# A change to a kernel

A Trainium2 kernel in Tile. Each change is traced through the code before it is run; then its result is given, and at the end why.

## The inputs

From the reference program:

~~~python
D_MODEL = 1024
BATCH = 1
SEQ = 128
DEPTH = 2
DEC_BATCH = 1
DEC_SEQ = 1024
PAST_LEN = 256
GRID_W = 64
N_EV = (DEPTH + 1) // 2
N_OD = DEPTH // 2
D_FF = 4 * D_MODEL
ALPHA = (2.0 * DEPTH) ** 0.25
BETA = (8.0 * DEPTH) ** -0.25
LN_EPS = 1e-5
RMS_EPS = 1e-6
Q_BLOCK = 128
ROPE_THETA = 10000.0
HY_DIM = D_MODEL // 2
HY_ORDER = 2
HY_SHORT = 3
HY_BANDS = 16
HY_EMB = 2 * HY_BANDS + 1
HY_FILT_HID = 64
HY_DECAY_MIN = 3.0
HY_DECAY_MAX = 15.0
MLA_HEADS = 8
MLA_NOPE = 64
MLA_ROPE = 32
MLA_V = 64
MLA_Q_RANK = 256
MLA_KV_RANK = 128
CV_DIM = D_MODEL // 2
CV_WIDTH = 31
GQA_HEADS = 8
GQA_KV_HEADS = 2
GQA_HD = 64
EV_SPLITS = (3 * HY_DIM, 3 * HY_DIM + MLA_Q_RANK, 3 * HY_DIM + MLA_Q_RANK + MLA_KV_RANK)
EV_IN = EV_SPLITS[2] + MLA_ROPE
EV_OUT = HY_DIM + MLA_HEADS * MLA_V
OD_SPLITS = (2 * CV_DIM, 2 * CV_DIM + GQA_HEADS * GQA_HD, 2 * CV_DIM + (GQA_HEADS + GQA_KV_HEADS) * GQA_HD)
OD_IN = OD_SPLITS[2] + GQA_KV_HEADS * GQA_HD
~~~

The reference program's inputs, by name, type and shape:

~~~text
x_prompt: float32 [1, 128, 1024]
x_sample: float32 [1, 1024, 1024]
cache_mla_ckv: float32 [1, 1, 256, 128]
cache_mla_krope: float32 [1, 1, 256, 32]
cache_gqa_k: float32 [1, 1, 256, 2, 64]
cache_gqa_v: float32 [1, 1, 256, 2, 64]
c: float32 [1, 1024]
c_ctx: float32 [1024]
ev_w_in: float32 [1, 1024, 1952]
hy_conv_w: float32 [1, 3, 1536]
hy_conv_b: float32 [1, 1536]
hy_filt_w1: float32 [1, 33, 64]
hy_filt_b1: float32 [1, 64]
hy_filt_w2: float32 [1, 64, 64]
hy_filt_b2: float32 [1, 64]
hy_filt_w3: float32 [1, 64, 2048]
hy_sin_freq: float32 [1, 64]
hy_decay: float32 [1, 2048]
hy_skip: float32 [1, 2, 512]
mla_q_norm_g: float32 [1, 256]
mla_w_uq: float32 [1, 256, 768]
mla_kv_norm_g: float32 [1, 128]
mla_w_ukv: float32 [1, 128, 1024]
ev_w_out: float32 [1, 1024, 1024]
od_w_in: float32 [1, 1024, 1792]
cv_dw_w: float32 [1, 31, 512]
cv_dw_b: float32 [1, 512]
cv_ln_g: float32 [1, 512]
cv_ln_b: float32 [1, 512]
gqa_q_norm_g: float32 [1, 64]
gqa_k_norm_g: float32 [1, 64]
od_w_out: float32 [1, 1024, 1024]
ada_w: float32 [2, 1024, 6144]
ada_b: float32 [2, 6144]
ln_g: float32 [2, 2, 1024]
ln_b: float32 [2, 2, 1024]
mlp_w1: float32 [2, 1024, 4096]
mlp_b1: float32 [2, 4096]
mlp_w2: float32 [2, 4096, 1024]
mlp_b2: float32 [2, 1024]
~~~

## The kernel

This version passes the check below. Parts that the changes do not touch are left out, as marked.

~~~python
import math
from collections import deque
from itertools import chain
import numpy as np
import concourse.bass as bass
import concourse.tile as tile
from concourse import mybir
from concourse.masks import make_identity
F32 = mybir.dt.float32
F32R = mybir.dt.float32r
AF = mybir.ActivationFunctionType
ALU = mybir.AluOpType
AX = mybir.AxisListType
D = 1024
NS = 1024
NP = 128
NT = NS + NP
# ... lines 18 to 20 left out
CW = 31
# ... lines 22 to 26 left out
GQA_SCALE = 64.0 ** -0.5
CHUNKS = ((0, 384), (384, 384), (768, 256))
# ... lines 29 to 43 stand in the diff
def _round_r(x):
    b = np.ascontiguousarray(x, np.float32).view(np.uint32).astype(np.uint64)
    b = (b + 0x7FF + ((b >> 12) & 1)) & 0xFFFFF000
    return b.astype(np.uint32).view(np.float32)
def _hl(x64):
    h = _round_r(x64.astype(np.float32))
    low = _round_r((x64 - h.astype(np.float64)).astype(np.float32))
    return h, low
# ... lines 52 to 60 left out
def constants():
# ... lines 62 to 71 left out
    for cs, fn in enumerate((np.cos, np.sin)):
        for r in range(2):
            for i in range(12):
                k = reps[r] if i < 8 else partners[r]
                ti = tl[i] if i < 8 else tl[i - 4]
                m = fn(np.pi * (2 * k[None, :] + 1) * ti[:, None] / 2048.0)
                fd[cs, r, :, i, 0], fd[cs, r, :, i, 1] = _hl(m)
# ... lines 79 to 88 stand in the diff
        for ab, sgn in enumerate((1.0, -1.0)):
            for par in range(2):
                for j in range(2):
                    tt = 2 * (128 * j + p) + par
# ... lines 93 to 97 left out
        h, low = _hl(row)
        zr[0, q], zr[1, q], zr[2, q] = h, h, low
        def ca(tt, sgn):
# ... lines 101 to 112 stand in the diff
    pi = np.zeros((128, 2, 2, 128), np.float32)
    for cs, fn in enumerate((np.cos, np.sin)):
        pd[:, cs, 0], pd[:, cs, 1] = _hl(fn(th))
        pi[:, cs, 0], pi[:, cs, 1] = _hl(fn(th.T) / 128.0)
    c["pdft"] = pd
    c["pinv"] = pi
    def rope(r):
        n = np.arange(NS)
        inv = 10000.0 ** (-np.arange(0, r, 2, dtype=np.float64) / r)
# ... lines 122 to 137 left out
    cond = np.stack([f["c"][0], f["c_ctx"]], 0)
# ... lines 139 to 182 left out
OUTS = {
    "y": (NT, D),
    "o_ckv": (NP, 128),
    "o_kr": (NP, 32),
# ... lines 187 to 207 stand in the diff
    def r(self, n=None, o=0):
# ... lines 209 to 292 stand in the diff
    def free(self):
        for b in self.bufs:
            b.free()
class Ring:
    def __init__(self, bufs, n):
        self.bufs, self.i = bufs, -1
        self.views = [(b, n * j) for b in bufs for j in range(b.n // n)]
    def get(self):
        self.i = (self.i + 1) % len(self.views)
        return self.views[self.i]
    def free(self):
        for b in self.bufs:
            b.free()
class Banks:
    def __init__(self, ap):
        self.ap, self.clock = ap, 0
        self.time = [0] * 8
    def get(self, k=1, among=range(8)):
        best = None
        for i in range(0, 9 - k):
            ts = self.time[i : i + k]
            if None in ts or i not in among or i + k - 1 not in among:
                continue
            if best is None or max(ts) < best[0]:
                best = (max(ts), i)
        if best is None:
            raise RuntimeError("no banks")
        for i in range(best[1], best[1] + k):
            self.time[i] = None
        return Bank(self, best[1], k)
    def put(self, b):
        for i in range(b.i, b.i + b.k):
            self.clock += 1
            self.time[i] = self.clock
class Bank:
    def __init__(self, banks, i, k):
        self.banks, self.i, self.k = banks, i, k
    def __call__(self, n=512, j=0, o=0, p=slice(None)):
        return self.banks.ap[p, self.i + j, o : o + n]
    def wide(self, n):
        return self.banks.ap[:, self.i : self.i + self.k].rearrange("p a b -> p (a b)")[:, :n]
    def view(self, n):
        return self.banks.ap[:, self.i : self.i + self.k, :n]
# ... lines 336 to 347 stand in the diff
        nc.vector.memset(self.ones, 1.0)
        self.small = cp.tile([128, 256], F32, name="small")
        self.small_i = 0
# ... lines 351 to 359 stand in the diff
        self.tt(low.r(n)[p], src, h.r(n)[p], ALU.subtract, eng=eng)
        return h, low
# ... lines 362 to 367 left out
    def ld(self, out, in_):
        self.nc.sync.dma_start(out=out, in_=in_)
    def load(self, ap, n, top=False):
        b = self.fa(n, top)
        out = b.f(n)
        if len(ap.shape) == 3:
            out = out.rearrange("p (a b) -> p a b", a=ap.shape[1])
        self.ld(out, ap)
        return b
    def load_split(self, ap, n):
        raw = self.load(ap, n)
        out = self.split(raw.f(n), n)
        raw.free()
        return out
    def misc(self, n, name):
        return self.cp.tile([128, n], F32, name=name)
    def mm(self, out, lhsT, rhs, start, stop):
        self.nc.tensor.matmul(out, lhsT, rhs, start=start, stop=stop)
    def mm3(self, out, lh, ll, rh, rl, start, stop):
        self.mm(out, lh, rh, start, False)
        self.mm(out, lh, rl, False, False)
        self.mm(out, ll, rh, False, stop)
    def tr(self, out, in_):
        self.nc.tensor.transpose(out, in_, self.ident)
    def tt(self, out, a, b, op, eng=None):
        (eng or self.nc.vector).tensor_tensor(out=out, in0=a, in1=b, op=op)
    def ts(self, out, a, s1, op0, s2=None, op1=None, eng=None):
        kw = {} if op1 is None else dict(op1=op1)
        (eng or self.nc.vector).tensor_scalar(out=out, in0=a, scalar1=s1, scalar2=s2, op0=op0, **kw)
    def stt(self, out, a, s, b, op0, op1):
        self.nc.vector.scalar_tensor_tensor(out=out, in0=a, scalar=s, in1=b, op0=op0, op1=op1)
    def act(self, out, in_, func, **kw):
        self.nc.scalar.activation(out=out, in_=in_, func=func, **kw)
    def cpy(self, out, in_):
        self.nc.scalar.copy(out=out, in_=in_)
# ... lines 403 to 405 left out
        self.ts(e, mean, eps, ALU.add, eng=g)
        self.tt(out, e, self.nhalf[:, :n], ALU.pow, eng=g)
    def spare(self, n=None):
        while self.later and n != 0:
            if next(self.later[0], self) is self:
                self.later.popleft()
            elif n is not None:
                n -= 1
    def ada_setup(self):
        nc, A = self.nc, self.A
# ... lines 416 to 418 left out
        self.act(e, c, AF.Exp, scale=-1.0)
# ... lines 420 to 427 left out
        nc, A = self.nc, self.A
# ... lines 429 to 433 left out
        bank = self.bk.get()
        for hf in range(2):
# ... lines 436 to 450 left out
        src = b2().rearrange("p (b i r) -> p i b r", b=4, i=4)[:, :, :, 0:2]
# ... lines 452 to 458 left out
        for _ in self.ada_steps(l, g):
            pass
    def mcol(self, l, q, f, cond):
        return self.modT[l][:, 2 * q + f // 4, f % 4, cond : cond + 1]
# ... lines 463 to 469 left out
    def bcast(self, ap, n):
        b = self.fa(n)
        self.ld(b.f(n), ap.to_broadcast([128, n]))
# ... lines 473 to 495 stand in the diff
            self.tr(bank(128, o=128 * j), xs[j])
        if f % 4 == 0:
            H.bufs.append(self.ra(3072))
        hh, hl = (H.bufs[-1].r(384, 768 * (f % 4) + 384 * i) for i in range(2))
        t = self.fa(384)
        for cond, (a, b) in enumerate(((0, 384),) if c < 2 else ((0, 256), (256, 384))):
            sc, sh = self.mcol(l, 3 * s + 1, f, cond), self.mcol(l, 3 * s, f, cond)
# ... lines 503 to 508 left out
    def h_chunk(self, l, s, c, xt):
        H = Chunk()
# ... lines 511 to 524 left out
        wh, wl = self.load_split(wap, 1024)
# ... lines 526 to 534 left out
        nc, A = self.nc, self.A
# ... lines 536 to 538 left out
        w2 = self.load_rows(A["fw2"], 128)
        cols = self.misc(3, "fcol")
        self.ld(cols, A["fcol"])
        src, wt, kk = z, w1, 33
# ... lines 543 to 573 left out
        nc, A = self.nc, self.A
# ... lines 575 to 590 left out
        ab = {}
# ... lines 592 to 676 left out
    def inproj_hyena(self, H):
        nc, A = self.nc, self.A
# ... lines 679 to 682 left out
        for t in range(12):
# ... lines 684 to 701 left out
            if t < 4:
                nc.gpsimd.memset(y.f(2, 1025), 0.0)
                self.Z.append(y)
# ... lines 705 to 712 stand in the diff
        for j in range(9):
            bank = self.bk.get()
            for k in range(8):
                hh, hl = (v[:, 128 * (j % 3) : 128 * (j % 3) + 128] for v in H[k][j // 3])
                self.mm3(bank(w), hh, hl, W[k][0].r(w), W[k][1].r(w), k == 0, k == 7)
            evac(j, bank)
# ... lines 719 to 747 stand in the diff
            pts = []
            for ct in ct2:
                z = self.Z[ct]
# ... lines 751 to 772 left out
            s3 = self.ra(256)
            nc.vector.tensor_copy(out=s3.r(256)[0:3], in_=b(256)[0:3])
            b.free()
            for x in pts:
# ... lines 777 to 784 stand in the diff
                self.ld(sp.f().rearrange("p (a b) -> p a b", a=4), self.spec[n][q, :, :, 256 * hf : 256 * hf + 256])
                bs = []
                for ab in range(2):
                    src = ab if ke else 1 - ab
                    b = self.bk.get()
                    for par in range(2):
# ... lines 791 to 802 stand in the diff
                    self.cpy(ob.f(256, 256 * i), bs[i](256, o=256))
                for i in range(2):
                    self.tt(abx.f(256, 256 * i), bs[i](256), ob.f(256, 256 * i), ALU.add)
                    self.tt(abp.f(256, 256 * i), bs[i](256), ob.f(256, 256 * i), ALU.subtract)
# ... lines 807 to 876 stand in the diff
            for b, nm in ((pd, "pdft"), (pi, "pinv")):
                g.dma_start(out=b.r(), in_=A[nm].rearrange("p c s k -> p (c s k)"))
            b = self.bk.get()
            for ct in range(4):
# ... lines 881 to 883 left out
            cs = []
# ... lines 885 to 891 left out
            hr, hi = sp.f(512), sp.f(512, 512)
# ... lines 893 to 915 left out
            for ct in range(4):
                self.tr(b(128, o=128 * ct), yt.f(128, 128 * ct))
            yt.free()
            for ct in range(4):
                self.hy_gate(n, ct, 1027, 128, b(128, o=128 * ct), skip)
# ... lines 921 to 941 stand in the diff
            self.ld(self.yd[0][ct][:, 0:1024], z.f(1024, 1))
            self.ld(self.yd[0][ct][:, 1024:1152], z.f(128, 1027))
            z.free()
    def hy_gate(self, n, ct, o, w, y, skip):
        x = self.load(self.xd[4 * n + ct][:, o : o + w], w)
        t = self.fa(w)
        z = self.Z[ct].f(w, o)
        self.stt(t.f(w), z, skip[:, 4 * n + ct : 4 * n + ct + 1], y, ALU.mult, ALU.add)
# ... lines 950 to 1016 stand in the diff
            g.memset(h.f(KEYS_ALL)[96:97], 1.0)
        pads = [self.fa(96) for _ in range(2)]
        for p in pads:
            g.memset(p.f(96)[:, 0:64], 0.0)
        def put_ck(bank, n, o):
            self.cpy(ck[0].r(n, o), bank(n))
            self.tt(ck[1].r(n, o), bank(n), ck[0].r(n, o), ALU.subtract)
            bank.free()
        def put_kr(bank, n, o):
            for i, (h, low) in enumerate(self.K):
                hs, ls = h.r(n, o)[64:96], low.r(n, o)[64:96]
                self.cpy(hs, bank(n)[64:96])
                self.tt(ls, bank(n)[64:96], hs, ALU.subtract)
            bank.free()
        b, b2 = self.bk.get(), self.bk.get()
        for j in range(2):
            self.tr(b(128, o=128 * j), cckv.f(128, 128 * j))
            nc.vector.tensor_copy(out=pads[j].f(32, 64), in_=ckr.f(32, 32 * j))
            self.tr(b2(128, o=128 * j)[0:96], pads[j].f(96))
        put_ck(b, 256, 0)
        put_kr(b2, 256, 0)
# ... lines 1038 to 1056 stand in the diff
            b = self.bk.get(1, MISCB)
            self.mm3(b(n), wh.r(128, 128 * pr), wl.r(128, 128 * pr), ck[0].r(n, o), ck[1].r(n, o), True, True)
            for i in range(2):
                h, low = self.K[2 * (pr % 2) + i]
                src = b(n)[64 * i : 64 * i + 64]
# ... lines 1062 to 1064 left out
    def mla_values(self, gr, ck, wkv):
        wh, wl = wkv
# ... lines 1067 to 1081 left out
        for _ in range(2):
# ... lines 1083 to 1195 left out
        for _ in prep(units[0], qs):
# ... lines 1197 to 1274 left out
        for pair in self.K:
# ... lines 1276 to 1290 left out
        self.tt(x.f(), x.f(), lg.f(), ALU.mult, eng=nc.gpsimd)
        self.tt(x.f(), x.f(), lb.f(), ALU.add, eng=nc.gpsimd)
        return x
    def out_proj(self, l, xsrc):
        nc, A = self.nc, self.A
        W = [self.load_split(A["w_out"][l, k], 1024) for k in range(8)]
# ... lines 1297 to 1328 left out
        for h, low in W:
# ... lines 1330 to 1334 left out
    def stream(self, raws, parts, eng=None):
        def get(ap, a=1):
            b, o = raws.get()
            raw = b.f(1024, o)
            self.ld(raw.rearrange("p (a n) -> p a n", a=a) if a > 1 else raw, ap)
            h, low = (b.r(1024, o) for b, o in (parts.get(), parts.get()))
            self.cpy(h, raw)
            self.tt(low, raw, h, ALU.subtract, eng=eng)
            return h, low
        return get
    def mlp(self, l, h2, dst, work):
        nc, A = self.nc, self.A
        b1 = self.misc(32, f"b1_{l}")
# ... lines 1348 to 1361 left out
        parts = Ring([self.ra(3072) for _ in range(3)], 1024)
        weights = self.stream(raws, parts)
        nxt = h2
# ... lines 1365 to 1370 stand in the diff
                for k in range(8):
                    self.mm3(bank(384), wh[:, 128 * k : 128 * k + 128], wl[:, 128 * k : 128 * k + 128], *h2[k], k == 0, k == 7)
                if ff % 4 == 0:
                    hid.append(self.ra(3072))
# ... lines 1375 to 1385 left out
            nxt = Chunk()
# ... lines 1387 to 1389 left out
            for s in range(2):
# ... lines 1391 to 1393 left out
                for fp in range(16):
                    wh, wl = weights(A["w2"][l, 2 * fp : 2 * fp + 2, :, 512 * s : 512 * s + 512].rearrange("a p n -> p a n"), 2)
# ... lines 1396 to 1404 left out
                        work(c, 1 + s, ff)
# ... lines 1406 to 1411 stand in the diff
                    t = self.fa(512)
                    self.tt(t.f(), banks[jj](), gate.f(512, 512 * s), ALU.mult)
                    banks[jj].free()
# ... lines 1415 to 1423 left out
            for b in (lg, lb, gs, gp):
                if b is not None:
                    b.free()
# ... lines 1427 to 1432 stand in the diff
        half = self.misc(4 * (CW + 3), "dwhalf")
# ... lines 1434 to 1440 left out
    def inproj_conv(self, H, chunks, lo, hi, rate, last, ahead=()):
        A = self.A
# ... lines 1443 to 1446 left out
        nxt = fetch(0)
        for i in range(4):
            buf, ws = self.conv_in[i], nxt
# ... lines 1450 to 1474 left out
        n, buf, out, o = hi - lo, self.conv_in[i], self.conv_out[i].f(hi - lo, lo), (CW + 3) * i
# ... lines 1476 to 1532 left out
        out, per = Chunk(), 3072 // (2 * n)
# ... lines 1534 to 1544 left out
        nc, A = self.nc, self.A
        g = nc.gpsimd
        rope = self.load(A["ropeg"].rearrange("p s j d -> p (s j d)"), 1024)
# ... lines 1548 to 1618 left out
        def tile(i, j, h, w):
            n = 256 if i else 512
            bank = self.bk.get()
            for k in range(8):
                hh, hl = (v[:, 128 * (j % 3) : 128 * (j % 3) + 128] for v in h[k])
                self.mm3(bank(n), hh, hl, *w[k], k == 0, k == 7)
            evac(i, j, bank)
# ... lines 1626 to 1647 left out
    def gqa(self, QT, K, V):
# ... lines 1649 to 1671 left out
        def kviews(pr, i):
            k1, k2 = K[pr // 2]
            full = lambda o, n: k1.r(n, o)
# ... lines 1675 to 1682 left out
        for pair in K:
            for b in pair:
                b.free()
    def run(self):
        nc, A = self.nc, self.A
        self.yd = [self.dram.tile([8, 128, NT], F32, name=f"yd{l}") for l in range(2)]
        self.ada_setup()
        self.ada_group(0, 0)
# ... lines 1691 to 1697 stand in the diff
        rope = self.load(A["ropem"].rearrange("p s j d -> p (s j d)"), 512)
        def evac(j, bank):
            sq, uu = self.fa(256), self.fa(480)
# ... lines 1701 to 1721 left out
            self.ld(UU[j], uu.f(480))
            uu.free()
# ... lines 1724 to 1738 stand in the diff
        x2 = self.x2 = self.dram.tile([NT, D], F32, name="x2")
        H1 = [Chunk() for _ in range(3)]
# ... lines 1741 to 1745 left out
        def work(c, part, i):
            if c and part == 0:
                next(ada, None)
            if c == 2 and part == 2 and i >= 8:
                next(aside, None)
# ... lines 1751 to 1760 stand in the diff
            tile(1, j, H1[j // 3], wkv)
            self.spare(CONV_RATE[2])
        wkv.free()
# ... lines 1764 to 1770 left out
        def rest():
            for j in range(6, 9):
                tile(0, j, H1[2], wq)
                yield
            done()
            wq.free()
# ... lines 1777 to 1782 stand in the diff
        self.conv_ln()
        self.mark("conv norm")
# ... lines 1785 to 1801 stand in the diff
        tc.tile_pool(name="psum", bufs=1, space=bass.MemoryType.PSUM) as pp,
# ... lines 1803 to 1809 stand in the diff
        return k
# ... lines 1811 to 1816 left out
    A = {k: nc.dram_tensor(k, v.shape, mybir.dt.from_np(v.dtype), kind="ExternalInput").ap() for k, v in arrays.items()}
    for k, s in OUTS.items():
        A[k] = nc.dram_tensor(k, s, F32, kind="ExternalOutput").ap()
# ... lines 1820 to 1831 left out
~~~

## The check

Each version is built for the chip and then run in the instruction-level simulator with its race detector on. The run must end, and the outputs must be finite and agree with the reference within bounds. A version can fail by a data race, a semaphore race, a deadlock, NaN or inf, wrong values, a read of memory that it has not written, or a refusal by the build. The simulator fills memory that was never written with NaN and refuses most reads of bytes that still belong to an earlier tile. Tile gives a tile its slot at its first write; tiles of one tag take their slots in the order in which the code first writes them, while other ready work may be reordered; a deadlock over slots is found when the kernel is built.

## Change 1, to the kernel above

~~~diff
--- before.py
+++ after.py
@@ -29,15 +29,14 @@
 KEYS = PAST + NS
 KEYS_ALL = KEYS + NP
 BLOCK = 3072
-BLOCKS = 16
-CELL = 16
-SETTINGS = (((300, 1.0), (2000, 1.0), 0.5, 0.3, 5.0), ((100, 0.5), (2000, 1.0), 0.5, 0.5, 5.0))
+BLOCKS = 32
+SLACK = 300
+KEEP = 4
 POOL_TAPS = 9
 LAG = 2
-ZT = 4
-WEAVE = "iiffff"
-ADA_RATE = 2, 4, 4, 4
+ADA_RATE = 2
 GSUB = 1
+MOST = 99, 99
 CONV_RATE = 16, 16, 8, 8
 MAXB, STB, PVB, MISCB = (0, 1), (2, 3, 4), (5, 6), (7,)
 UW = 1156
@@ -79,10 +78,9 @@
     c["fdft"] = fd
     p = np.arange(128)
     zf = np.zeros((4, 128, 2, 2, 2, 2, 128), np.float32)
-    zi = np.zeros((4, 128, 4, 2, 256), np.float32)
-    zm = np.zeros((128, 4, 2, 2), np.float32)
+    zi = np.zeros((4, 128, 2, 1026), np.float32)
     zr = np.zeros((3, 4, 128), np.float32)
-    te = 2 * np.arange(257)
+    te = 2 * np.arange(258)
     to = 2 * np.arange(256) + 1
     for q in range(4):
         k = kt[q]
@@ -101,12 +99,10 @@
             a = np.pi * (2 * k[:, None] + 1) * tt[None, :] / 2048.0
             return (np.cos(a) + sgn * np.sin(a)) / 2048.0
         sp = 1.0 if q < 2 else -1.0
-        for gi, m in enumerate((ca(te, sp), ca(te[:256], -sp), ca(to, sp), ca(to, -sp))):
-            zi[gi, :, q, 0], zi[gi, :, q, 1] = _hl(m[:, :256])
-        zm[:, q, 0, 0], zm[:, q, 1, 0] = _hl(ca(te, sp)[:, 256])
+        full = np.concatenate([ca(te, sp), ca(to, sp), ca(to, -sp), ca(te[:256], -sp)], 1)
+        zi[q, :, 0], zi[q, :, 1] = _hl(full)
     c["zfwd"] = zf
     c["zinv"] = zi
-    c["zmid"] = zm
     c["zrow"] = zr
     th = np.pi * (2 * p[None, :] + 1) * p[:, None] / 256.0
     pd = np.zeros((128, 2, 2, 128), np.float32)
@@ -187,21 +183,9 @@
     "o_k": (NP, 128),
     "o_v": (NP, 128),
 }
-class Void:
-    shape = ()
-    count = 0
-    def __getattr__(self, name):
-        return self
-    def __getitem__(self, key):
-        return self
-    def __call__(self, *args, **kw):
-        Void.count += 1
-        return self
-    def __iter__(self):
-        return iter((self, self))
 class Buf:
-    def __init__(self, arena, k, off, n, ap):
-        self.arena, self.k, self.off, self.n, self.ap = arena, k, off, n, ap
+    def __init__(self, arena, block, off, n, ap):
+        self.arena, self.block, self.off, self.n, self.ap = arena, block, off, n, ap
     def f(self, n=None, o=0):
         n = self.n - o if n is None else n
         return self.ap[:, self.off + o : self.off + o + n]
@@ -209,84 +193,83 @@
         return self.f(n, o).bitcast(F32R)
     def free(self):
         self.arena.release(self)
-class Recorder:
-    def __init__(self):
-        self.log = []
-    def alloc(self, n, kind):
-        self.log.append([-(-n // CELL) * CELL, kind, Void.count, 1 << 30])
-        return Buf(self, len(self.log) - 1, 0, n, Void())
+class Arena:
+    def __init__(self, pool):
+        self.pool, self.clock = pool, 0
+        self.kind = [None] * BLOCKS
+        self.tile = [None] * BLOCKS
+        self.holes = [[(0, BLOCK, 0)] for _ in range(BLOCKS)]
+        self.used = self.peak = 0
+        self.most = {"f": BLOCKS, "r": BLOCKS}
+    def _empty(self, b):
+        return sum(h[1] - h[0] for h in self.holes[b]) == BLOCK
+    def _window(self, hs, n, top):
+        best, k = None, 0
+        while k < len(hs):
+            e = k
+            while e + 1 < len(hs) and hs[e + 1][0] == hs[e][1]:
+                e += 1
+            length = hs[e][1] - hs[k][0]
+            if length >= n:
+                if top:
+                    cand = ((0, length, max(h[2] for h in hs[k : e + 1])), hs[e][1] - n)
+                    if best is None or cand < best:
+                        best = cand
+                else:
+                    for i in range(k, e + 1):
+                        tot, age = 0, 0
+                        for j in range(i, e + 1):
+                            tot += hs[j][1] - hs[j][0]
+                            age = max(age, hs[j][2])
+                            if tot >= n:
+                                old = age <= self.clock - SLACK
+                                score = (0, length, age) if old else (1, age, length)
+                                if best is None or score < best[0]:
+                                    best = (score, hs[i][0])
+                                break
+            k = e + 1
+        return best
+    def alloc(self, n, kind, top=False):
+        n = -(-n // 16) * 16
+        best = None
+        in_use = sum(self.kind[b] == kind and not self._empty(b) for b in range(BLOCKS))
+        for b in range(BLOCKS):
+            if self.kind[b] == kind and (in_use < self.most[kind] or not self._empty(b)):
+                w = self._window(self.holes[b], n, top)
+                if w and (best is None or w[0] < best[0]):
+                    best = (w[0], b, w[1])
+        if in_use < self.most[kind] and (best is None or best[0][0] == 1 and sum(x != kind for x in self.kind) > KEEP):
+            for b in range(BLOCKS):
+                if self.kind[b] != kind and self._empty(b):
+                    age = max(h[2] for h in self.holes[b])
+                    if best is None or (1, age, 0) < best[0]:
+                        best = ((1, age, 0), b, BLOCK - n if top else 0)
+        if best is None:
+            raise RuntimeError(f"arena full: {n} of {kind}: {self.kind} {[sum(h[1] - h[0] for h in x) for x in self.holes]}")
+        _, b, off = best
+        if self.kind[b] != kind:
+            self.kind[b] = kind
+            self.tile[b] = self.pool.tile([128, BLOCK], F32, name=f"blk{b}_{self.clock}", tag=f"blk{b}")
+            self.holes[b] = [(0, BLOCK, max(h[2] for h in self.holes[b]))]
+        out = []
+        for x, y, t in self.holes[b]:
+            if y <= off or x >= off + n:
+                out.append((x, y, t))
+                continue
+            if x < off:
+                out.append((x, off, t))
+            if y > off + n:
+                out.append((off + n, y, t))
+        self.holes[b] = out
+        self.used += n
+        self.peak = max(self.peak, self.used)
+        return Buf(self, b, off, n, self.tile[b])
     def release(self, buf):
-        self.log[buf.k][3] = Void.count
-def plan(log, reuse, extend, fresh, fit, mix):
-    cells = BLOCK // CELL
-    kinds = {"f": 1, "r": 2}
-    freed = np.full((BLOCKS, cells), -(1 << 30), np.int64)
-    death = np.zeros((BLOCKS, cells), np.int64)
-    typed = np.zeros((BLOCKS, cells), np.int8)
-    out = []
-    for n, kind, birth, end in log:
-        w, kd = n // CELL, kinds[kind]
-        live = death > birth
-        other = (typed == 3 - kd).any(1)
-        best = None
-        for b in range(BLOCKS):
-            lv = live[b]
-            empty = not lv.any()
-            bad = lv | (typed[b] == 3 - kd)
-            anew = False
-            if empty and bad.any():
-                options = [(bad, False), (np.zeros(cells, bool), True)]
-            else:
-                options = [(bad, False)]
-            for bd, anew in options:
-                c = np.concatenate([[0], np.cumsum(bd)])
-                ok = np.flatnonzero(c[w:] - c[:-w] == 0)
-                if not len(ok):
-                    continue
-                edge = [x for x in ok if x == 0 or bd[x - 1] or x + w == cells or bd[x + w]]
-                for x in edge:
-                    last = freed[b].max() if anew else freed[b, x : x + w].max()
-                    cost = reuse[1] * max(0.0, 1.0 - (birth - last) / reuse[0])
-                    if empty:
-                        cost += fresh + (0.1 if anew else 0.0)
-                    else:
-                        far = death[b][lv].max()
-                        cost += extend[1] * min(1.0, max(0, end - far) / extend[0])
-                    lo = x
-                    while lo > 0 and not bd[lo - 1]:
-                        lo -= 1
-                    hi = x + w
-                    while hi < cells and not bd[hi]:
-                        hi += 1
-                    cost += fit * (hi - lo - w) / cells
-                    if not anew and other[b]:
-                        cost += mix
-                    if best is None or cost < best[0]:
-                        best = (cost, b, x, anew)
-        if best is None:
-            plan.failed = len(out), live, typed
-            return None
-        _, b, x, anew = best
-        if anew:
-            typed[b] = 0
-            freed[b] = freed[b].max()
-        typed[b, x : x + w] = kd
-        death[b, x : x + w] = end
-        freed[b, x : x + w] = end
-        out.append((b, x * CELL, anew))
-    return out
-class Arena:
-    def __init__(self, pool, places):
-        self.pool, self.places, self.k = pool, places, 0
-        self.tile = [None] * BLOCKS
-    def alloc(self, n, kind):
-        b, off, anew = self.places[self.k]
-        self.k += 1
-        if anew or self.tile[b] is None:
-            self.tile[b] = self.pool.tile([128, BLOCK], F32, name=f"blk{b}_{self.k}", tag=f"blk{b}")
-        return Buf(self, self.k - 1, off, n, self.tile[b])
-    def release(self, buf):
-        pass
+        self.clock += 1
+        h = self.holes[buf.block]
+        h.append((buf.off, buf.off + buf.n, self.clock))
+        h.sort()
+        self.used -= buf.n
 class Chunk(list):
     def __init__(self):
         self.bufs = []
@@ -336,12 +319,12 @@
     def free(self):
         self.banks.put(self)
 class Kern:
-    def __init__(self, nc, A, cp, arena, P, dram):
-        self.nc, self.A = nc, A
-        self.cp, self.ar, self.bk, self.dram = cp, arena, Banks(P), dram
+    def __init__(self, tc, A, cp, pool, P, dram):
+        self.tc, self.nc, self.A = tc, tc.nc, A
+        self.cp, self.ar, self.bk, self.dram = cp, Arena(pool), Banks(P), dram
+        nc = self.nc
         self.ident = cp.tile([128, 128], F32, name="ident")
-        if not isinstance(nc, Void):
-            make_identity(nc, self.ident)
+        make_identity(nc, self.ident)
         self.nhalf = cp.tile([128, 16], F32, name="nhalf")
         nc.vector.memset(self.nhalf, -0.5)
         self.ones = cp.tile([128, 64], F32, name="ones")
@@ -351,9 +334,9 @@
         self.later = deque()
         self.mark = lambda name: None
     def fa(self, n, top=False):
-        return self.ar.alloc(n, "f")
+        return self.ar.alloc(n, "f", top)
     def ra(self, n, top=False):
-        return self.ar.alloc(n, "r")
+        return self.ar.alloc(n, "r", top)
     def split(self, src, n, p=slice(None), eng=None, top=False):
         h, low = self.ra(n, top), self.ra(n, top)
         self.cpy(h.r(n)[p], src)
@@ -473,23 +456,18 @@
         return b
     def h_first(self):
         A = self.A
-        H, bufs = [], [self.ra(3072, True) for _ in range(6)]
+        H = []
         for f in range(8):
             x = self.load(A["xT"][128 * f : 128 * f + 128], NT)
-            at = [[divmod(6 * f + 3 * s + c, 8) for c in range(3)] for s in range(2)]
-            view = lambda s, c, n=384: bufs[at[s][c][0]].r(n, 384 * at[s][c][1])
-            for c in range(3):
-                for cond, (a, b) in enumerate(((0, 384),) if c < 2 else ((0, 256), (256, 384))):
-                    sc, sh = self.mcol(0, 1, f, cond), self.mcol(0, 0, f, cond)
-                    self.act(view(0, c)[:, a:b], x.f(384, 384 * c)[:, a:b], AF.Identity, scale=sc, bias=sh)
+            hh, hl = self.ra(NT, True), self.ra(NT, True)
             for cond, (a, b) in enumerate(((0, NS), (NS, NT))):
                 sc, sh = self.mcol(0, 1, f, cond), self.mcol(0, 0, f, cond)
+                self.act(hh.r()[:, a:b], x.f()[:, a:b], AF.Identity, scale=sc, bias=sh)
                 self.ts(x.f()[:, a:b], x.f()[:, a:b], sc, ALU.mult, sh, ALU.add)
-            for c in range(3):
-                self.tt(view(1, c), x.f(384, 384 * c), view(0, c), ALU.subtract, eng=self.nc.gpsimd if f % 2 else None)
+            self.tt(hl.r(NT), x.f(NT), hh.r(NT), ALU.subtract, eng=self.nc.gpsimd if f % 2 else None)
             x.free()
-            H.append([(view(0, c), view(1, c)) for c in range(3)])
-        return H, bufs
+            H.append((hh, hl))
+        return H
     def h_tile(self, l, s, c, xs, H, f):
         bank = self.bk.get()
         for j in range(3):
@@ -705,8 +683,6 @@
             else:
                 self.ld(self.xd[t - 4][:, 1:1155], y.f(1154, 1))
                 y.free()
-            if t == ZT:
-                self.hyena_tables()
             self.mark(f"in-proj hyena {t}")
     def inproj_tok(self, wap, w, H, evac):
         W = [self.load_split(wap[:, k], w) for k in range(8)]
@@ -719,29 +695,21 @@
         for h, low in W:
             h.free()
             low.free()
-    def hyena_tables(self):
-        A, g = self.A, self.nc.gpsimd
-        zrow = self.misc(512, "zrow").bitcast(F32R)
-        g.dma_start(out=zrow[0:3], in_=A["zrow"].rearrange("r q k -> r (q k)"))
-        zf = []
-        for q in range(4):
-            for ab in range(2):
-                b = self.ra(1024, True)
-                g.dma_start(out=b.r(), in_=A["zfwd"][q, :, ab].rearrange("p r j s k -> p (r j s k)"))
-                zf.append(b)
-        self.hy_tables = zrow, zf
     def hyena(self):
         nc, A = self.nc, self.A
         g = nc.gpsimd
         skip = self.misc(8, "skip")
         self.ld(skip.rearrange("p (o t) -> p o t", t=4), A["skip"])
-        zrow, zf = self.hy_tables
-        zmid = self.misc(16, "zmid").bitcast(F32R)
-        g.dma_start(out=zmid, in_=A["zmid"].rearrange("p q s n -> p (q s n)"))
-        zi = []
-        for gi in range(4):
+        zrow = self.ra(512)
+        g.dma_start(out=zrow.r()[0:3], in_=A["zrow"].rearrange("r q k -> r (q k)"))
+        zf, zi = [], []
+        for q in range(4):
             b = self.ra(2048, True)
-            g.dma_start(out=b.r(), in_=A["zinv"][gi].rearrange("p q s n -> p (q s n)"))
+            g.dma_start(out=b.r(), in_=A["zfwd"][q].rearrange("p a r j s k -> p (a r j s k)"))
+            zf.append(b)
+        for q in range(4):
+            b = self.ra(2052, True)
+            g.dma_start(out=b.r(2052), in_=A["zinv"][q].rearrange("p s n -> p (s n)"))
             zi.append(b)
         def forward_in(ct2):
             pm = {}
@@ -777,8 +745,9 @@
                 for y in x:
                     y.free()
             return pm, s3
-        def forward(n, hf, UV):
+        def conv(n, hf):
             pm, s3 = forward_in((2 * hf, 2 * hf + 1))
+            UV = []
             for q in range(4):
                 ke = q < 2
                 sp = self.fa(1024)
@@ -791,12 +760,12 @@
                         out = b(256, o=256 * par)
                         extra = src == 0 and par == 0
                         for j in range(2):
-                            o, zq = (par * 2 + j) * 256, zf[2 * q + ab]
+                            o = ((ab * 2 + par) * 2 + j) * 256
                             h, low = pm[src, par]
-                            self.mm3(out, zq.r(128, o), zq.r(128, o + 128), h.r(256, 256 * j), low.r(256, 256 * j),
+                            self.mm3(out, zf[q].r(128, o), zf[q].r(128, o + 128), h.r(256, 256 * j), low.r(256, 256 * j),
                                      j == 0, j == 1 and not extra)
                         if extra:
-                            self.mm(out, zrow[0:3, 128 * q : 128 * q + 128], s3.r(256)[0:3], False, True)
+                            self.mm(out, zrow.r(128, 128 * q)[0:3], s3.r(256)[0:3], False, True)
                     bs.append(b)
                 ob, abx, abp = self.fa(512), self.fa(512), self.fa(512)
                 for i in range(2):
@@ -807,70 +776,58 @@
                     bs[i].free()
                 w2 = lambda ap: ap.rearrange("p (a b) -> p a b", a=2)
                 hb = lambda i: sp.f(256, 256 * i).unsqueeze(1).to_broadcast([128, 2, 256])
-                p1, p2, r1, r2 = ob, self.fa(512), self.fa(512), abp
-                self.tt(w2(r1.f()), w2(abp.f()), hb(1), ALU.mult, eng=g)
-                self.tt(w2(r2.f()), w2(abp.f()), hb(3), ALU.mult, eng=g)
+                p1, p2, r1 = ob, self.fa(512), self.fa(512)
                 self.tt(w2(p1.f()), w2(abx.f()), hb(0), ALU.mult)
                 self.tt(w2(p2.f()), w2(abx.f()), hb(2), ALU.mult)
-                self.tt(p1.f(256), p1.f(256), p2.f(256, 256), ALU.subtract)
-                self.tt(p1.f(256, 256), p1.f(256, 256), p2.f(256), ALU.add)
-                self.tt(r1.f(256), r1.f(256), r2.f(256, 256), ALU.add)
-                self.tt(r1.f(256, 256), r1.f(256, 256), r2.f(256), ALU.subtract)
+                self.tt(w2(r1.f()), w2(abp.f()), hb(1), ALU.mult, eng=g)
+                self.tt(w2(abp.f()), w2(abp.f()), hb(3), ALU.mult, eng=g)
+                r2 = abp
+                y, yx = abx, self.fa(512)
+                self.tt(y.f(256), p1.f(256), p2.f(256, 256), ALU.subtract)
+                self.tt(y.f(256, 256), p1.f(256, 256), p2.f(256), ALU.add)
+                self.tt(yx.f(256), r1.f(256), r2.f(256, 256), ALU.add)
+                self.tt(yx.f(256, 256), r1.f(256, 256), r2.f(256), ALU.subtract)
                 res = []
-                for op, t, eng in ((ALU.add, abx, g), (ALU.subtract, p2, None)):
-                    self.tt(t.f(), p1.f(), r1.f(), op, eng=eng)
+                for op, t, eng in ((ALU.add, p1, g), (ALU.subtract, p2, None)):
+                    self.tt(t.f(), y.f(), yx.f(), op, eng=eng)
                     res.append(self.split(t.f(512), 512, eng=eng))
                 UV.append(res)
-                self.spare(ADA_RATE[2 * n + hf])
-                for b in (sp, p1, p2, abx, abp, r1):
+                self.spare(ADA_RATE)
+                for b in (sp, p1, p2, abx, abp, r1, yx):
                     b.free()
-                if q < 3:
-                    yield
             for h, low in pm.values():
                 h.free()
                 low.free()
             s3.free()
-            yield
-        def inverse(n, hf, UV):
-            groups = ((0, 0, 1), (0, 1, 0), (1, 0, 1), (1, 1, 0))
             for i in range(2):
+                ct = 2 * hf + i
+                bs = [self.bk.get() for _ in range(3)]
+                groups = ((0, 0, 258, 0, 0, 0, 1), (1, 0, 256, 258, 1, 0, 1), (1, 256, 256, 514, 1, 1, 0), (2, 0, 256, 770, 0, 1, 0))
+                for bi, bo, wd, zo, pmn, ve, vo in groups:
+                    for q in range(4):
+                        h, low = UV[q][pmn]
+                        lo = 256 * (ve if q < 2 else vo) + 128 * i
+                        self.mm3(bs[bi](wd, o=bo), h.r(128, lo), low.r(128, lo), zi[q].r(wd, zo), zi[q].r(wd, 1026 + zo),
+                                 q == 0, q == 3)
+                mt = self.fa(512)
+                self.cpy(mt.f(256), bs[2](256))
+                self.cpy(mt.f(256, 256), bs[1](256, o=256))
                 y = self.fa(1024)
                 yv = y.f(1024)
-                for par in range(2):
-                    bs = []
-                    for gi in (2 * par, 2 * par + 1):
-                        pmn, ve, vo = groups[gi]
-                        tabs = [(zi[gi].r(), 256)] + [(zmid, 2)] * (gi == 0)
-                        for tab, wd in tabs:
-                            b = self.bk.get()
-                            for q in range(4):
-                                h, low = UV[q][pmn]
-                                lo, o = 256 * (ve if q < 2 else vo) + 128 * i, 2 * wd * q
-                                self.mm3(b(wd), h.r(128, lo), low.r(128, lo), tab[:, o : o + wd], tab[:, o + wd : o + 2 * wd],
-                                         q == 0, q == 3)
-                            if wd == 2:
-                                nc.vector.tensor_copy(out=yv[:, 512:513], in_=b(1))
-                                b.free()
-                            else:
-                                bs.append(b)
-                    mt, (b0, b1) = self.fa(256), bs
-                    self.cpy(mt.f(256), b1(256))
-                    b1.free()
-                    self.tt(yv[:, par:512:2], b0(256), mt.f(256), ALU.add)
-                    if par == 0:
-                        self.tt(yv[:, 1022:512:-2], b0(255, o=1), mt.f(255, 1), ALU.subtract)
-                    else:
-                        self.tt(yv[:, 1023:512:-2], b0(256), mt.f(256), ALU.subtract)
-                    b0.free()
-                    mt.free()
-                if i:
-                    for res in UV:
-                        for h, low in res:
-                            h.free()
-                            low.free()
-                self.hy_gate(n, 2 * hf + i, 1, 1024, yv, skip)
+                self.tt(yv[:, 0:512:2], bs[0](256), mt.f(256), ALU.add)
+                self.tt(yv[:, 1:512:2], bs[1](256), mt.f(256, 256), ALU.add)
+                self.tt(yv[:, 1022:512:-2], bs[0](255, o=1), mt.f(255, 1), ALU.subtract)
+                self.tt(yv[:, 1023:512:-2], bs[1](256), mt.f(256, 256), ALU.subtract)
+                nc.vector.tensor_copy(out=yv[:, 512:513], in_=bs[0](1, o=256))
+                for b in bs:
+                    b.free()
+                mt.free()
+                self.hy_gate(n, ct, 1, 1024, yv, skip)
                 y.free()
-                yield
+            for res in UV:
+                for h, low in res:
+                    h.free()
+                    low.free()
         def conv_prompt(n):
             sp = self.load(self.pspec[n][:, :], 1024)
             pd, pi = self.ra(512), self.ra(512)
@@ -921,21 +878,12 @@
             b.free()
             for b in (sp, pd, pi):
                 b.free()
-        order = [(n, hf) for n in range(2) for hf in range(2)]
-        UV = []
-        for _ in forward(*order[0], UV):
-            pass
-        for k, (n, hf) in enumerate(order):
-            nxt = []
-            f = forward(*order[k + 1], nxt) if k < 3 else iter(())
-            inv = inverse(n, hf, UV)
-            for step in WEAVE:
-                next(f if step == "f" else inv, None)
-            UV = nxt
-            self.mark(f"hyena conv {n} {hf}")
-            if k % 2 == 0:
-                conv_prompt(n)
-        for b in (*zf, *zi):
+        for n in range(2):
+            for hf in range(2):
+                conv(n, hf)
+                self.mark(f"hyena conv {n} {hf}")
+            conv_prompt(n)
+        for b in (zrow, *zf, *zi):
             b.free()
         for ct in range(4):
             z = self.Z[ct]
@@ -950,67 +898,13 @@
         self.tt(z, t.f(w), x.f(w), ALU.mult, eng=self.nc.gpsimd if w > 512 else None)
         x.free()
         t.free()
-    def mla_queries(self, UU):
-        A = self.A
-        rope = self.load(A["ropem"].rearrange("p s j d -> p (s j d)"), 512)
-        self.Q = Q = self.dram.tile([9, 128, 768], F32, name="qd")
-        W = []
-        for k in range(2):
-            raw, w = self.load(A["w_uq"][:, k], 768), self.ra(1536)
-            self.cpy(w.r(768), raw.f(768))
-            self.tt(w.r(768, 768), raw.f(768), w.r(768), ALU.subtract, eng=self.nc.gpsimd)
-            raw.free()
-            W.append(w)
-        yield
-        for c in range(3):
-            uu = self.fa(768)
-            self.ld(uu.f(768).rearrange("p (j d) -> p j d", j=3), UU[3 * c : 3 * c + 3, :, 0:256].rearrange("j p d -> p j d"))
-            cq = []
-            for k in range(2):
-                b = self.bk.get()
-                for jj in range(3):
-                    self.tr(b(128, o=128 * jj), uu.f(128, 256 * jj + 128 * k))
-                cq.append(self.split(b(384), 384))
-                b.free()
-            uu.free()
-            yield
-            for jj in range(3):
-                j = 3 * c + jj
-                for gr in range(2):
-                    bank = self.bk.get()
-                    for k in range(2):
-                        h, low = (v.r(128, 128 * jj) for v in cq[k])
-                        self.mm3(bank(384), h, low, W[k].r(384, 384 * gr), W[k].r(384, 768 + 384 * gr), k == 0, k == 1)
-                    q = self.fa(384)
-                    self.cpy(q.f(384), bank(384))
-                    bank.free()
-                    if j < 8:
-                        t = self.fa(128)
-                        qv = q.f(384).rearrange("p (h d) -> p h d", h=4)
-                        for ax in range(2):
-                            src = qv[:, :, 64 + 16 * ax : 80 + 16 * ax].rearrange("p h (b c) -> p h b c", b=2)
-                            tv = t.f(64, 64 * ax).rearrange("p (h b c) -> p h b c", h=4, b=2)
-                            sn = rope.f(16, 256 + 32 * j + 16 * ax).rearrange("p (b c) -> p b c", b=2)
-                            self.tt(tv, src[:, :, ::-1], sn.unsqueeze(1).to_broadcast([128, 4, 2, 8]), ALU.mult)
-                        cs = rope.f(32, 32 * j).unsqueeze(1).to_broadcast([128, 4, 32])
-                        self.tt(qv[:, :, 64:96], qv[:, :, 64:96], cs, ALU.mult)
-                        for ax in range(2):
-                            d = qv[:, :, 64 + 16 * ax : 80 + 16 * ax]
-                            self.tt(d, d, t.f(64, 64 * ax).rearrange("p (h d) -> p h d", h=4), ALU.add)
-                        t.free()
-                    self.ld(Q[j][:, 384 * gr : 384 * gr + 384], q.f(384))
-                    q.free()
-                    yield
-            for pair in cq:
-                for b in pair:
-                    b.free()
-        for b in (*W, rope):
-            b.free()
     def mla_prep(self, UU):
         nc, A = self.nc, self.A
         g = nc.gpsimd
+        rope = self.load(A["ropem"].rearrange("p s j d -> p (s j d)"), 512)
         cckv = self.load(A["c_ckv"], 256)
         ckr = self.load(A["c_kr"], 64)
+        cq = [None] * 6
         ck = [self.ra(KEYS_ALL, True), self.ra(KEYS_ALL, True)]
         self.K = [(self.ra(KEYS_ALL, True), self.ra(KEYS_ALL, True)) for _ in range(4)]
         for h, _ in self.K:
@@ -1038,19 +932,58 @@
         cckv.free()
         ckr.free()
         for c in range(3):
-            bs = [self.bk.get() for _ in range(2)]
+            bs = [self.bk.get() for _ in range(4)]
             for jj in range(3):
-                uu = self.load(UU[3 * c + jj][:, 256:480], 224)
-                self.tr(bs[0](128, o=128 * jj), uu.f(128))
-                self.tr(bs[1](128, o=128 * jj)[0:96], uu.f(96, 128))
+                uu = self.load(UU[3 * c + jj], 480)
+                for i in range(3):
+                    self.tr(bs[i](128, o=128 * jj), uu.f(128, 128 * i))
+                self.tr(bs[3](128, o=128 * jj)[0:96], uu.f(96, 384))
                 uu.free()
-            put_ck(bs[0], 384, 256 + 384 * c)
-            put_kr(bs[1], 384, 256 + 384 * c)
+            for i in range(2):
+                cq[3 * i + c] = self.split(bs[i](384), 384, top=True)
+                bs[i].free()
+            put_ck(bs[2], 384, 256 + 384 * c)
+            put_kr(bs[3], 384, 256 + 384 * c)
         for b in pads:
             b.free()
         self.mark("mla latents")
+        wh, wl = self.load_split(A["w_uq"].rearrange("p k n -> p (k n)"), 1536)
+        Q = self.dram.tile([9, 128, 768], F32, name="qd")
+        for gr in range(2):
+            for j in range(9):
+                c, jj = divmod(j, 3)
+                bank = self.bk.get()
+                for k in range(2):
+                    h, low = (v.r(128, 128 * jj) for v in cq[3 * k + c])
+                    o = 768 * k + 384 * gr
+                    self.mm3(bank(384), h, low, wh.r(384, o), wl.r(384, o), k == 0, k == 1)
+                q = self.fa(384)
+                self.cpy(q.f(384), bank(384))
+                bank.free()
+                if j < 8:
+                    t = self.fa(128)
+                    qv = q.f(384).rearrange("p (h d) -> p h d", h=4)
+                    for ax in range(2):
+                        src = qv[:, :, 64 + 16 * ax : 80 + 16 * ax].rearrange("p h (b c) -> p h b c", b=2)
+                        tv = t.f(64, 64 * ax).rearrange("p (h b c) -> p h b c", h=4, b=2)
+                        sn = rope.f(16, 256 + 32 * j + 16 * ax).rearrange("p (b c) -> p b c", b=2)
+                        self.tt(tv, src[:, :, ::-1], sn.unsqueeze(1).to_broadcast([128, 4, 2, 8]), ALU.mult)
+                    cs = rope.f(32, 32 * j).unsqueeze(1).to_broadcast([128, 4, 32])
+                    self.tt(qv[:, :, 64:96], qv[:, :, 64:96], cs, ALU.mult)
+                    for ax in range(2):
+                        d = qv[:, :, 64 + 16 * ax : 80 + 16 * ax]
+                        self.tt(d, d, t.f(64, 64 * ax).rearrange("p (h d) -> p h d", h=4), ALU.add)
+                    t.free()
+                self.ld(Q[j][:, 384 * gr : 384 * gr + 384], q.f(384))
+                q.free()
+        for pair in cq:
+            for b in pair:
+                b.free()
+        for b in (wh, wl, rope):
+            b.free()
+        self.mark("mla queries")
         wkv = self.load_split(A["w_ukv"], 1024)
-        return ck, wkv
+        return Q, ck, wkv
     def mla_keys(self, pr, ck, wkv):
         wh, wl = wkv
         for o, n in ((0, 512), (512, 512), (1024, 384)):
@@ -1365,6 +1298,7 @@
         for c in range(3):
             h2 = nxt
             hid = []
+            self.ar.most["f"] = 99
             for ff in range(32):
                 wh, wl = weights(A["w1"][l, ff].rearrange("p k m -> p (k m)"))
                 bank = self.bk.get()
@@ -1406,6 +1340,7 @@
                     if fp % 2 and s == 0:
                         next(ahead, None)
                     if s == 1 and fp == 12:
+                        self.ar.most["f"] = 99
                         lg, lb = (self.bcast(A[v][2 * l + 1 : 2 * l + 2], 1024) for v in ("ln_g", "ln_b"))
                 for jj in range(3):
                     gate = gp if 3 * c + jj == 8 else gs
@@ -1427,6 +1362,7 @@
             self.mark(f"mlp {l} down {c}")
         raws.free()
         parts.free()
+        self.ar.most["f"] = BLOCKS
     def conv_setup(self):
         dw = self.misc(4 * (CW + 3), "dw")
         self.ld(dw.rearrange("p (t j) -> p t j", t=4), self.A["dw"])
@@ -1691,7 +1627,8 @@
         self.mark("ada 0")
         self.filter_spectra()
         self.mark("filters")
-        Hv, bufs = self.h_first()
+        H = self.h_first()
+        Hv = [[(h.r(384, 384 * c), low.r(384, 384 * c)) for c in range(3)] for h, low in H]
         self.inproj_hyena(Hv)
         UU = self.dram.tile([9, 128, 480], F32, name="uu")
         qg, kg = self.bcast(A["qng"], 256), self.bcast(A["kvng"], 128)
@@ -1724,15 +1661,15 @@
         self.inproj_tok(A["w_ml"], 416, Hv, evac)
         for b in (qg, kg, rope):
             b.free()
-        for b in bufs:
-            b.free()
+        for h, low in H:
+            h.free()
+            low.free()
         self.mark("in-proj latent")
-        self.later.extend((self.ada_steps(0, 1), self.mla_queries(UU), self.ada_steps(0, 2)))
+        self.later.extend(self.ada_steps(0, g) for g in (1, 2))
         self.hyena()
         self.spare()
-        ck, wkv = self.mla_prep(UU)
-        self.mla(self.Q, ck, wkv)
-        self.spare()
+        Q, ck, wkv = self.mla_prep(UU)
+        self.mla(Q, ck, wkv)
         self.mark("mla")
         h2 = self.out_proj(0, A["x"])
         self.mark("out-proj 0")
@@ -1751,10 +1688,12 @@
         self.mlp(0, h2, x2, work)
         for _ in chain(ada, aside):
             pass
+        self.ar.most["f"] = MOST[0]
         self.conv_setup()
         self.inproj_conv(H1, (0, 1), 0, 753, CONV_RATE[0], False, self.h_steps(1, 0, 2, x2, H1[2]))
         self.inproj_conv(H1, (2,), 753, 1182, CONV_RATE[1], True)
         self.mark("in-proj conv")
+        self.ar.most["f"] = MOST[1]
         wkv = self.gqa_weights(512, 256)
         QT, KT, V, tile, done = self.gqa_prep()
         for j in range(9):
@@ -1777,6 +1716,7 @@
             H1[2].free()
         self.later.append(rest())
         self.mark("in-proj gqa")
+        self.ar.most["f"] = BLOCKS
         self.gqa(QT, K, V)
         self.spare()
         self.mark("gqa")
@@ -1785,17 +1725,7 @@
         h2 = self.out_proj(1, x2)
         self.mark("out-proj 1")
         self.mlp(1, h2, A["y"], lambda c, part, i: None)
-def places(A):
-    void, rec = Void(), Recorder()
-    Void.count = 0
-    Kern(void, A, void, rec, void, void).run()
-    for setting in SETTINGS:
-        out = plan(rec.log, *setting)
-        if out is not None:
-            return out
-    raise RuntimeError("no room")
 def build(tc, A, wrap=None):
-    at = places(A)
     with (
         tc.tile_pool(name="const", bufs=1) as cp,
         tc.tile_pool(name="arena", bufs=1) as ap,
@@ -1803,7 +1733,7 @@
         tc.tile_pool(name="dram", bufs=1, space=bass.MemoryType.DRAM) as dp,
     ):
         P = pp.tile([128, 8, 512], F32, name="P")
-        k = Kern(tc.nc, A, cp, Arena(ap, at), P, dp)
+        k = Kern(tc, A, cp, ap, P, dp)
         if wrap:
             wrap(k)
         k.run()
~~~

### Trace

1. The hunks, in order.
- Constants: `BLOCKS` 16 to 32; `SLACK`, `KEEP`, `MOST` added; `ADA_RATE` becomes a scalar.
- `constants`: `zi` becomes (4, 128, 2, 1026), `te` has 258 entries, `zmid` is removed.
- `Void`, `Recorder`, `plan` removed; a new online `Arena` opens tiles `[128, BLOCK]` under tags `blk{b}`.
- `Kern.__init__`, `fa`, `ra`: take `tc` and the pool, and pass `top` on.
- `h_first`: 16 buffers of `NT` columns replace six of 3072.
- `hyena_tables` folds into `hyena`: `zrow` 512, `zf` 4 × 2048, `zi` 4 × 2052.
- `forward` and `inverse` merge into `conv`, with three PSUM banks per channel tile; `conv_prompt` moves after both halves.
- `mla_queries` folds into `mla_prep`: four banks per chunk, `cq`, DRAM tile `qd`.
- `mlp`, `run`: writes to `most["f"]`; new calls and frees.
- `places` removed; `build` passes the pool `ap`.

2. The SBUF limit. One block is 3072 × 4 = 12,288 B per partition. The `arena` pool has `bufs=1`, so each tag touched costs one block. The old 16 tags took 196,608 B. The Trainium skill, page "SBUF — State Buffer", gives 224 KiB active and about 208 KiB = 212,992 B after the descriptor scratch. 17 tags are 208,896 B and leave about 4,000 B. 18 tags are 221,184 B, over the usable size; 19 are 233,472 B, over the active 229,376 B. Printed `const` tiles: `ident` 512, `nhalf` 64, `ones` 256, `small` 1,024, `dw` and `dwhalf` 544 each (4 × 34 × 4), `b1` 2 × 128, `skip` 32, `fcol` 12: 3,244 B before padding and before `modT`. The number of distinct tags decides the matter.

3. What bounds the tags? A tile opens at `if self.kind[b] != kind:`. The gate is `in_use < self.most[kind] and (best is None or best[0][0] == 1 and sum(x != kind for x in self.kind) > KEEP)`. `most` starts at 32 for both kinds; `most["f"]` is later set to 99, 99, 99, 99 or `BLOCKS`, and `most["r"]` is never changed. No cap is below 32. An untouched block has kind `None`, counts as empty and has age 0, so it scores (1, 0, 0). With `top=False`, a hole of the same kind scores `(0, length, age)` only if `age <= self.clock - SLACK`, otherwise `(1, age, length)`. Never-used remainders have age 0, so even they are not old until `clock` reaches 300.

4. Allocation by hand, `top=False`, clock below 300.
- First `fa(n)`: `best` is None, block 0 opens.
- Second `fa(n)`: the remainder of block 0 scores (1, 0, length) with length > 0. The count of blocks not of kind "f" is 31 > 4. Block 1 scores (1, 0, 0), which is smaller, so block 1 opens.
- Third `fa(n)`: the remainders score (1, 0, >0) and a freed hole scores (1, age ≥ 1, ·). Block 2 opens.
- First `ra(n)`: no "r" block exists, so the next untouched block opens. An emptied "f" block has age ≥ 1 and loses to age 0.
- This continues until no untouched block remains or `sum(x != kind ...)` falls to 4, which needs 28 blocks of that kind.
Each non-top allocation in this phase therefore adds a tag. The 18th comes after at most 17 earlier ones.

5. How many releases come before that? `clock` rises once per `release`, and each release needs an earlier allocation. Clock 300 thus needs 300 allocations. To stay under 18 tags, fewer than 18 of them could be non-top. The bodies of `ada_steps` and `filter_spectra` are left out and are not guessed at. The printed helpers default to `top=False`: `load_split` makes three non-top allocations per call (`load`, then two in `split`), and `bcast` makes one. In `h_first` each of 8 trips has one non-top `load` of 1152, plus two `ra(NT, True)`; a block holds two of those (2 × 1152 = 2304 ≤ 3072), so the 16 need 8 "r" blocks live together.

6. Suppose the clock had already passed 300 with few tags open. A `top=False` request whose only fitting holes were freed within the last 300 releases scores 1 with an age above 0, and (1, 0, 0) still wins. In `hyena`, `zi` takes four blocks, since 2052 rounds to 2064 and two do not fit in 3072; `zf` takes four more at 2048 each. One `conv` call makes per `q` seven `fa` and four `ra(512)`, all non-top. With 16 such trips, every one that cannot be met by an old hole opens a new tag. In `mlp`, `parts` holds 3 whole blocks and `hid` gains 8 per chunk; `ra(3072)` needs an entirely old block or opens another. On either path the count passes 18 and moves toward 32 tags, 393,216 B. The pool does not fit, and that is known at build time.

7. The inverse tables. `full` is 258 + 256 + 256 + 256 = 1026 columns, at offsets 0, 258, 514, 770, as the `zo` values in `groups`. Old group 0 (even, `sp`; 0, 0, 1) matches the first tuple, old 2 the second, old 3 the third, old 1 the fourth. The low part starts at `1026 + zo`; the last read ends at 1026 + 770 + 256 = 2052. Column 256 of `bs[0]` is t = 512, the old `zmid` value.

8. Two groups in `bs[1]`. The group at columns 0 to 255 ends (`q == 3`) before the one at 256 to 511 starts. The Trainium skill, page "PSUM — Partial Sum Buffer", says a first matmul clears the written-bits of the bank but not its data, and that matmuls complete in program order. The first sum survives. Each `tt` has a single PSUM input, the other being `mt` in SBUF.

9. The forward products. The `zf[q]` offset `((ab * 2 + par) * 2 + j) * 256` reaches 1792, plus 256 = 2048. `y = abx` is written after `p1` and `p2` have read `abx`; `r1` reads `abp` before the in-place multiply. The GpSimd operands `y`, `yx`, `p1` and `abp` are all SBUF. The algebra equals the old form.

10. `mla_prep`. `uu` columns 0 to 255 go to `bs[0]`, `bs[1]`; 256 to 383 to `bs[2]`; 384 to 479 to `bs[3]`, the old 256 + 128. `cq[3 * i + c]` is written for all six indices before `cq[3 * k + c]` is read. Weight offsets 768k + 384gr end at 1536. Whether `w_uq` permits `"p k n -> p (k n)"` rests on a layout that is left out. `Q` is fully written before `mla`, which is also left out.

11. Weighing. Steps 7 to 10 found no fault in values or indices. Steps 3 to 6 show an allocator that prefers untouched blocks among 32, where at most 17 fit in a partition. This does not depend on the schedule and comes before any instruction is simulated. The forecast is a refusal by the build for lack of SBUF space.

Verdict before the run: the build refuses it (chance of passing: 3 in 100).

### Result

The version was refused by the build.

~~~text
ValueError: Not enough space for pool "arena" with 384 kb per partition, max_allocated=0 in MemoryType.SB. There was 198.03125 kb per partition left
  Pool allocated at kernel.py:1731
  line 1751, in kernel: build(tc, A)
  line 1730, in build: tc.tile_pool(name="const", bufs=1) as cp,
~~~

## Trying a fix

Steps 2 to 6 found this fault. The message's 384 kb is their 393,216 B: all 32 tags of 12 KiB. Of the 198.03125 kb left, 16 blocks take 192 and 17 would take 204. Both the limit and the preference for untouched blocks need repair: a lower limit alone leaves allocations scattered.

~~~diff
--- before.py
+++ after.py
@@ -30,7 +30,5 @@
 KEYS_ALL = KEYS + NP
 BLOCK = 3072
-BLOCKS = 32
-SLACK = 300
-KEEP = 4
+BLOCKS = 16
 POOL_TAPS = 9
 LAG = 2
@@ -212,20 +210,8 @@
             length = hs[e][1] - hs[k][0]
             if length >= n:
-                if top:
-                    cand = ((0, length, max(h[2] for h in hs[k : e + 1])), hs[e][1] - n)
-                    if best is None or cand < best:
-                        best = cand
-                else:
-                    for i in range(k, e + 1):
-                        tot, age = 0, 0
-                        for j in range(i, e + 1):
-                            tot += hs[j][1] - hs[j][0]
-                            age = max(age, hs[j][2])
-                            if tot >= n:
-                                old = age <= self.clock - SLACK
-                                score = (0, length, age) if old else (1, age, length)
-                                if best is None or score < best[0]:
-                                    best = (score, hs[i][0])
-                                break
+                start = hs[e][1] - n if top else hs[k][0]
+                cand = ((0, length, max(h[2] for h in hs[k : e + 1])), start)
+                if best is None or cand < best:
+                    best = cand
             k = e + 1
         return best
@@ -237,7 +223,8 @@
             if self.kind[b] == kind and (in_use < self.most[kind] or not self._empty(b)):
                 w = self._window(self.holes[b], n, top)
-                if w and (best is None or w[0] < best[0]):
-                    best = (w[0], b, w[1])
-        if in_use < self.most[kind] and (best is None or best[0][0] == 1 and sum(x != kind for x in self.kind) > KEEP):
+                key = (self._empty(b),) + w[0] if w else None
+                if w and (best is None or key < best[0]):
+                    best = (key, b, w[1])
+        if in_use < self.most[kind] and best is None:
             for b in range(BLOCKS):
                 if self.kind[b] != kind and self._empty(b):
~~~

Sixteen blocks take 192 of the 198.03 kb. The allocator now fills the tightest gap of a partly used block and opens another only when none fits. In `hyena`, the tables, `pm` and `UV` need about 11 "r" blocks and the printed "f" buffers about 3. The risk is `arena full`, most likely in `mlp`, where `parts`, `hid` and the chunks take about 13 blocks, or in left-out parts. Reuse adds waits but no change of values. Chance of passing: 62 in 100.

The patched version passed the check.

The run confirms that the patched version builds and passes in the simulator; it was not run on a chip. The patch cures the fault and keeps the online arena. It gives up `SLACK` and `KEEP`: a gap that fits now always comes before the opening of a block, and age only ranks gaps of equal length or the blocks that could be opened. The new gap and opening rules were not tested apart from `BLOCKS = 16`. The forecast's block count for `mlp` guesses at left-out lines.

## Why change 1 failed

A pool with `bufs=1` and no tiles placed by hand (`offset=`) takes the full size of every tag opened in it, and that total must fit in what the other pools leave. The message gives both numbers: 384 kb for the pool and 198.03125 kb left. Before the change the `pool.tile` line had the same size, but `BLOCKS = 16` bounded the tags and `plan` placed every buffer within them.

On a chip. The build refuses this version, so no program exists and nothing reaches a chip.

The trace in hindsight. Steps 3 to 6 decided it, by the right cause. One limit was off by one block: step 11's "at most 17 fit in a partition" is false beside the other pools, since 16 fit. The 18th tag to which steps 4 to 6 count is over the limit, but the 17th already is too. Step 2 had summed only the printed `const` tiles. Step 5 could not count the allocations in the omitted bodies of `ada_steps` and `filter_spectra`; the message settles that the tags opened reached the full count. The refused build did not test the values of steps 7 to 10. The patched version leaves those lines as they were and passed, so their findings of no fault hold for the check, and the `w_uq` layout doubt of step 10 is settled.

To carry over. When a change raises the block count of an allocator that opens one tagged SBUF tile per block, multiply the tags it can reach by the block's bytes per partition and compare with what remains after the other pools. Check in the scoring whether an untouched block beats reuse, since then every tag may be opened.
